# A change to a kernel

A Trainium2 kernel in raw Bass. Each change is traced through the code before it is run; then its result is given, and at the end why.

## The inputs

From the reference program:

~~~python
D_MODEL = 1024
BATCH = 1
SEQ = 256
DEPTH = 1
MEM_LEN = 256
EPS = 1e-6
S5_WIDTH = 512
S5_GROUP = 16
S5_GROUPS = S5_WIDTH // S5_GROUP
S5_STATE = 64
SGU_WIDTH = 1024
SGU_HEADS = 8
SGU_HEAD_DIM = SGU_WIDTH // SGU_HEADS
CHUNK = 128
XATTN_HEADS = 4
XATTN_HEAD_DIM = D_MODEL // XATTN_HEADS
D_FF = ((8 * D_MODEL // 3 + 255) // 256) * 256
OFF_U = S5_WIDTH
OFF_V = OFF_U + SGU_WIDTH
OFF_GA = OFF_V + SGU_WIDTH
OFF_GB = OFF_GA + D_MODEL
IN_COLS = OFF_GB + D_MODEL
DEPTH_2 = 2
GRID_W = 64
CTX_LEN = 256
HEAD_DIM = 64
BRANCH_WIDTH = D_MODEL // 2
FOURIER_GROUP_DIM = 64
FOURIER_GROUPS = BRANCH_WIDTH // FOURIER_GROUP_DIM
CONV_WIDTH = BRANCH_WIDTH
CONV_KERNEL = 31
GQA_Q_HEADS = BRANCH_WIDTH // HEAD_DIM
GQA_GROUP = 4
GQA_KV_HEADS = GQA_Q_HEADS // GQA_GROUP
DIFF_QK_DIM = HEAD_DIM
DIFF_V_DIM = 2 * HEAD_DIM
DIFF_HEADS = BRANCH_WIDTH // DIFF_V_DIM
N_BRANCH = 4
FFN_HIDDEN = -(-8 * D_MODEL // (3 * 256)) * 256
ROPE_BASE = 10000.0
Q_BLOCK = 128
LN_EPS = 1e-5
def setup_inputs(seed=0):
    out = dict(first_inputs(seed))
    for name, value in second_inputs(seed + 1).items():
        if name != "x":
            out[name + "_2"] = value
    return out
def setup_inputs(seed=0):
    import zlib
    import numpy as np
    out = dict(_drawn_inputs(seed))
    spreads = {}
    factors = {'mix_norm_g': 4.762,
     's5_lam_re': 8.0,
     's5_lam_im': 3.506,
     's5_log_step': 3.547,
     's5_b_re': 4.925,
     's5_b_im': 4.935,
     's5_c_re': 4.946,
     's5_c_im': 4.872,
     'sgu_ln_g': 8.0,
     'sgu_ln_b': 8.0,
     'sgu_bias': 7.574,
     'xattn_norm_g': 8.0,
     'mem_norm_g': 8.0,
     'ffn_norm_g': 3.892,
     'norm_mix_2': 8.0,
     'conv_b_2': 8.0,
     'conv_ln_g_2': 8.0,
     'conv_ln_b_2': 8.0,
     'q_norm_2': 8.0,
     'k_norm_2': 8.0,
     'lam_q1_2': 4.222,
     'lam_k1_2': 3.076,
     'lam_q2_2': 3.802,
     'lam_k2_2': 5.47,
     'diff_norm_2': 8.0,
     'norm_ffn_2': 6.851,
     'final_norm_2': 2.904}
    for name, (base, spread) in spreads.items():
        noise = np.random.default_rng([zlib.crc32(name.encode()), seed]).standard_normal(out[name].shape)
        drawn = base * np.exp(spread * noise) if base else spread * noise
        out[name] = __import__('jax').numpy.asarray(drawn.astype(out[name].dtype))
    for name, factor in factors.items():
        out[name] = (out[name] * factor).astype(out[name].dtype)
    return out
~~~

## The kernel

This version passes the check below. Parts that the changes do not touch are left out, as marked.

~~~python
from contextlib import ExitStack
import concourse.bass as bass
from concourse import mybir
import numpy as np
F32 = mybir.dt.float32
F32R = mybir.dt.float32r
ALU = mybir.AluOpType
ACT = mybir.ActivationFunctionType
AX = mybir.AxisListType
P = 128
T = 256
D = 1024
DC = D // P
# ... lines 14 to 16 left out
FC = F // P
# ... lines 18 to 45 left out
def schedule():
    s = [("glu", 1), ("gate_a", 4), ("proj_a", 2), ("gate_b", 4), ("proj_b", 4),
         ("out", 4), ("mem_q", 4), ("mem_o", 4), ("ffn_up", 22), ("ffn_down", 11)]
    for p in ("c0", "x0", "c1", "x1"):
        if p == "c1":
            s += [(p + k, n) for k, n in (("kv", 1), ("dk", 2), ("dv", 2))]
        else:
            s += [(p + k, n) for k, n in (
                ("conv_u", 2), ("conv_g", 2), ("four", 2), ("q", 2), ("kv", 1), ("dq", 2), ("dk", 2), ("dv", 2),
                ("gate0", 4), ("proj0", 2), ("gate1", 4), ("proj1", 2), ("gate3", 4), ("proj3", 2),
                ("gate2", 4), ("proj2", 2), ("out", 4), ("ffn_up", 22), ("ffn_down", 11))]
    return s
ROW_KIND = ("proj_a", "ffn_down")
# ... lines 59 to 65 left out
def _number_units():
    at, uses = 0, [0] * 4
    for name, n in schedule():
        FIRST[name], COUNT[name], BANK_USES[name] = at, n, list(uses)
        at += n
        if name[2:] in BANKS:
            for k, banks in enumerate(BANKS[name[2:]]):
                UNIT_USES[name, k] = [(b, uses[b]) for b in banks]
                uses = [x + (b in banks) for b, x in enumerate(uses)]
# ... lines 75 to 78 left out
        else:
            uses = [x + (n - b + 3) // 4 for b, x in enumerate(uses)]
# ... lines 81 to 83 left out
def early_order():
# ... lines 85 to 87 left out
    for b, n in enumerate((4, 3, 3, 4, 3, 3, 4, 4)):
# ... lines 89 to 94 left out
EARLY_AT = {x: i for i, x in enumerate(EARLY)}
DENSE_AT = {x: i for i, x in enumerate([x for x in EARLY if x[0] != "ada"])}
# ... lines 97 to 101 left out
MID_BEFORE = {("gate_a", 2): (0,), ("proj_a", 1): (1,), ("gate_b", 1): (2,), ("gate_b", 3): (3,), ("proj_b", 2): (4,),
              ("out", 1): (5,), ("norm", 2): (6, 7)}
# ... lines 104 to 106 left out
    def __init__(self, first, turn=0):
        self.first, self.turn = first, turn
# ... lines 109 to 114 left out
def build(nc, t, out, consts):
    ctx = ExitStack()
    with ctx:
        def sb(name, shape, dt=F32):
            return ctx.enter_context(nc.sbuf_tensor(name, shape, dt))
        def sem(name):
            return ctx.enter_context(nc.semaphore(name))
# ... lines 122 to 139 left out
        with over:
            hx = over.enter_context(nc.sbuf_tensor("hx", [P, DC, T], F32))
            hc = over.enter_context(nc.sbuf_tensor("hc", [P, DC, T], F32))
# ... lines 143 to 160 left out
        ones = sb("ones", [P, P])
# ... lines 162 to 225 left out
        STORE = {"mem": dict(k=("c", 0), v=("w", 4096), q=("w", 6144), turned=7168, turned_rest=7680, exp=8192, step=256),
                 "gqa": dict(k=("h", 0), v=("h", 1024), q=("h", 1536), turned_rest=1024, exp=5504, turned=7040, step=512),
                 "diff": dict(k=("h", 0), v=("w", 0), q=("q", 0), turned_rest=1024, exp=5504, turned=7040, step=512)}
        SHARE = {"mem": dict(k=1, q=1, v=1), "gqa": dict(k=4, q=2, v=4), "diff": dict(k=1, q=1, v=1)}
        BUFFERS = {"mem": dict(k=MEM_HEADS, q=2, v=MEM_HEADS), "gqa": dict(k=1, q=2, v=1), "diff": dict(k=2, q=1, v=1)}
        WORDS = {"mem": dict(k=512, q=512, v=512), "gqa": dict(k=512, q=256, v=256), "diff": dict(k=512, q=256, v=512)}
        def kind_of(key):
            return key if key == "mem" else key[2:]
# ... lines 234 to 254 left out
        xaT, xaR, yT = hc[:, 0:4, :], hc[:, 4:8, :], hc[:, 4:8, :]
# ... lines 256 to 263 left out
        M = ctx.enter_context(nc.psum_tensor("M", [P, 4, 512], F32))
# ... lines 265 to 267 left out
        landed = [sem(f"landed{i}") for i in range(RAW)]
        high_ready, rest_ready, unit_done = sem("high_ready"), sem("rest_ready"), sem("unit_done")
        early_done, early_out = sem("early_done"), sem("early_out")
        ident_in, x_in, mem_in, ctx_in, masks_in, rows_in, braw_in, craw_in = [
            sem(x) for x in ("ident_in", "x_in", "mem_in", "ctx_in", "masks_in", "rows_in", "braw_in", "craw_in")]
        params_turned, params_out, tokens_turned, blocks_turned, blocks_out, mod_turned, sgu_turned, sgu_w_out = [
            sem(x) for x in ("params_turned", "params_out", "tokens_turned", "blocks_turned", "blocks_out", "mod_turned",
                             "sgu_turned", "sgu_w_out")]
        s5_pow, n_again_high, n_again = sem("s5_pow"), sem("n_again_high"), sem("n_again")
        x_out, s5_cblk, s5_add, ln_centred = sem("x_out"), sem("s5_cblk"), sem("s5_add"), sem("ln_centred")
        mid_in = [sem(f"mid_in{i}") for i in range(2)]
        fill_in = [sem(f"fill_in{i}") for i in range(2)]
        mid_done, fill_done, late_rows_in = sem("mid_done"), sem("fill_done"), sem("late_rows_in")
        bank_free = [sem(f"bank_free{i}") for i in range(4)]
        consts_in, params_in = sem("consts_in"), sem("params_in")
        sgu_in, dft_in, lam_in = sem("sgu_in"), sem("dft_in"), sem("lam_in")
        flats_set, dve_step, act_step, pool_step = sem("flats_set"), sem("dve_step"), sem("act_step"), sem("pool_step")
        turned, turned_out = sem("turned"), sem("turned_out")
        sq_ready, sum_ready, ms_ready, root_ready, scaled, n_high_ready, n_ready = [
            sem(x) for x in ("sq_ready", "sum_ready", "ms_ready", "root_ready", "scaled", "n_high_ready", "n_ready")]
        ada_row, ada_rows_in, mod_ready = sem("ada_row"), sem("ada_rows_in"), sem("mod_ready")
        silu_ready = sem("silu_ready")
        s5_act_in, s5_act, s5_coef_rows, s5_coef, s5_blk, s5_tab = [
            sem(x) for x in ("s5_act_in", "s5_act", "s5_coef_rows", "s5_coef", "s5_blk", "s5_tab")]
        s5_bt, s5_bu, s5_rot, s5_scan, s5_w, s5_y, s5_yout, xa_ready = [
            sem(x) for x in ("s5_bt", "s5_bu", "s5_rot", "s5_scan", "s5_w", "s5_y", "s5_yout", "xa_ready")]
        gelu_y, branch_ready, glu_sig, merged = [
            sem(x) for x in ("gelu_y", "branch_ready", "glu_sig", "merged")]
        ln_sum, ln_sq, ln_root, ln_ready, sgu_mm, sgu_out, m_split = [
            sem(x) for x in ("ln_sum", "ln_sq", "ln_root", "ln_ready", "sgu_mm", "sgu_out", "m_split")]
        h_ready, q_ready, k_ready, v_ready, scores, neg_max, expd, probs, probs_T, probs_T_high, attended, o_ready = [
            sem(x) for x in ("h_ready", "q_ready", "k_ready", "v_ready", "scores", "neg_max", "expd", "probs",
                             "probs_T", "probs_T_high", "attended", "o_ready")]
        probs_T_rest, op_high, op_rest = sem("probs_T_rest"), sem("op_high"), sem("op_rest")
        up_act, hid_ready = sem("up_act"), sem("hid_ready")
        z_ready, four1, four1c, four2 = sem("z_ready"), sem("four1"), sem("four1c"), sem("four2")
        conv_a, conv_sig, conv_step, conv_st, conv_stc, conv_root, conv_n = [
            sem(x) for x in ("conv_a", "conv_sig", "conv_step", "conv_st", "conv_stc", "conv_root", "conv_n")]
        qk_sq, qk_sum, qk_ms, qk_root, qk_n, qk_rot, d_rot, kd_dup, kd_dupc = [
# ... lines 307 to 312 stand in the diff
        block = ctx.enter_context(nc.Block())
        def col(name, c, n=1):
            return cols[:, COLS[name] + c:COLS[name] + c + n]
        def each_unit(eng, name, body, start=0):
            first, n = FIRST[name] + start, COUNT[name] - start
            turns = 0 if name.endswith("ffn_down") else n // 4
# ... lines 319 to 347 left out
        PASSES = (("c0", 0, 1), ("x0", 0, 0), ("c1", 1, 1), ("x1", 1, 0))
        NORM_H = [1, 2, 3, 4, 5, 6, 8, 7, 10, 9, 11, 12, 13]
        NORM_OF = {"c0": 4, "x0": 7, "c1": 9, "x1": 10}
# ... lines 351 to 356 stand in the diff
        HID_OF = {"": 0, "c0": 1, "x0": 2, "x1": 3}
        DVE_CHUNKS = HC
        CONV_STEPS = HC + DVE_CHUNKS * (TAPS - 1)
        SCALED = [DC * k for k in range(13)]
        NREADY = {k: DC * i for i, k in enumerate((2, 3, 4, 6, 7, 8, 9, 10, 11))}
        NHIGH, NHIGH_EVENTS = {}, {}
        count = 0
        for x in ("yb", "merged", 2, "o_mem", 3, 4, "c0", 6, 7, "x0", 8, 9, 10, "x1", 11):
# ... lines 365 to 378 left out
        FILL = {"mem": (), "diff": (("gate1", 0, 4), ("proj1", 0, 1)),
                "gqa": (("proj1", 1, 2), ("gate3", 0, 4), ("proj3", 0, 2), ("gate2", 0, 2))}
        AHEAD = {"mem": 0, "diff": 0, "gqa": 4}
# ... lines 382 to 391 left out
        def _tasks():
            g = group = head = 0
            for key, heads, maps in [("mem", MEM_HEADS, 1)] + [(p + k, h, n) for p in ("c0", "x0", "x1")
# ... lines 395 to 408 left out
        for key_, v_ in TASKS.items():
            for i_, x_ in enumerate(v_):
                if x_["end"]:
                    END_OF[key_, i_] = x_
        def keys_of(key):
            return (0, T) if key == "mem" else (T, T) if key[0] == "c" else (0, 2 * T)
        def operand(key, what, h):
            k0, nk = keys_of(key)
            kc = slice(k0 // P, (k0 + nk) // P)
            if key == "mem":
# ... lines 419 to 428 left out
        Q_AT = {"mem": (0, 512), "gqa": (3200, 256), "diff": (4480, 256)}
        def split_of(key, what, h):
# ... lines 431 to 435 left out
            if key == "mem" and what != "q":
# ... lines 437 to 445 left out
        def _splits():
            done = 0
            for key, tasks in TASKS.items():
                firsts = {x["h"]: i for i, x in reversed(list(enumerate(tasks)))}
                kind = kind_of(key)
                for at in range(-1, len(tasks)):
                    events = []
                    operands = [(what, h) for what in "kqv" for h in range(0, len(firsts), SHARE[kind][what])]
                    if kind == "mem":
# ... lines 455 to 466 left out
        def rows_to_columns(eng, grp, landed_):
            l, g = grp // 3, grp % 3
            flat_rope = rope[:, :, :].rearrange("p a t -> p (a t)")
            for q in range(4):
                for s in range(2):
                    at = s * 48 + g * 16 + q * 4
                    eng.dma_start(ada_rows[at:at + 4, l, :], flat_rope[32 * q + s:32 * q + s + 1, :]).then_inc(landed_, 16)
# ... lines 474 to 476 left out
        def _(sp):
# ... lines 478 to 481 left out
            for k, name in enumerate(("q_norm_2", "k_norm_2")):
# ... lines 483 to 489 left out
            sp.dma_start(gate[:, :, :].rearrange("p a t -> p (a t)").rearrange("p (a n) -> p a n", a=2),
                         t["mem"][0].rearrange("(a p) n -> p a n", p=P)).then_inc(mem_in, 16)
# ... lines 492 to 508 left out
            for k, name in enumerate(("lam_q1_2", "lam_k1_2", "lam_q2_2", "lam_k2_2")):
# ... lines 510 to 532 left out
            def load(u, src, dst=None):
# ... lines 534 to 539 left out
                if isinstance(u.turn, int) and u.turn == 0:
                    for i in MID_BEHIND_LOAD.get(u.first, ()):
                        load_mid(i)
                    for i in FILL_BEHIND_LOAD.get(u.first, ()):
# ... lines 544 to 570 left out
            load_cols("mem_o", t["w_xo"][0], 0)
            load_ffn("ffn_", t["w_gate"][0], t["w_up"][0], t["w_down"][0])
            for p, l in (("c0", 0), ("x0", 0), ("c1", 1), ("x1", 1)):
# ... lines 574 to 582 left out
                load_cols(p + "dk", w, 2816)
# ... lines 584 to 586 left out
                other = (hx if p == "c0" else hc)[:, :, :].rearrange("p a t -> p (a t)")
                if p != "x1":
                    sp.wait_ge(h_ready, 7 if p == "c0" else 9)
# ... lines 590 to 600 left out
        def _(pool):
            n = [0]
            def link(ins):
                n[0] += 1
                ins.then_inc(pool_step, 1)
                pool.wait_ge(pool_step, n[0])
            nc.gpsimd.memset(ones[:, :], 1.0).then_inc(flats_set, 1)
# ... lines 608 to 610 left out
            for i, c in enumerate(("s5_c_re", "s5_c_im")):
                pool.dma_start(craw[:, i, :, :], t[c].rearrange("o d (n g) c p -> (g c) (o d n) p", g=8)).then_inc(craw_in, 16)
            for i, b in enumerate(("s5_b_re", "s5_b_im")):
# ... lines 614 to 622 left out
            for i, (x, y, op) in enumerate((((cr, 0), (ci, 1), ALU.subtract), ((cr, 1), (ci, 0), ALU.add))):
# ... lines 624 to 630 left out
            def make_table(b):
# ... lines 632 to 646 left out
                    link(nc.gpsimd.tensor_tensor(one, hc_[:, r, :].unsqueeze(2).to_broadcast((P, 16, 16)),
                                                 ls_[:, r, :].unsqueeze(1).to_broadcast((P, 16, 16)), ALU.mult))
                    link(nc.gpsimd.tensor_tensor(s4[:, r], s4[:, r], one, ALU.add))
# ... lines 650 to 668 stand in the diff
            def begin(u, banks):
                pe.wait_ge(rest_ready, u.count(1))
                for b, n in banks:
# ... lines 672 to 676 left out
            def product(dst, wh, wr, xh, xr, first, last, skip=False, weights_move=False):
                ops = ((wh, xh), (wh, xr), (wr, xh)) if not weights_move else ((wh, xh), (wr, xh), (wh, xr))
                for i, (w, x) in enumerate(ops):
                    a, b = (x, w) if weights_move else (w, x)
                    ins = mm(dst, a, b, start=first and i == 0, stop=last and i == 2, skip_group_check=skip)
# ... lines 682 to 703 left out
            def quarter_unit(name, k, q):
# ... lines 705 to 715 left out
                else:
                    wh, wr = parts(u, DC)
                    o, c0 = q // 2, q % 2 * 4
                    for c in range(c0, c0 + 4):
# ... lines 720 to 723 left out
            def whole_units(name, k0, before={}):
                for k in range(k0, COUNT[name]):
                    if k in before:
                        before[k]()
                    for q in range(4):
                        quarter_unit(name, k, q)
            def cols_linear(name, before={}, chunk=None, start=0, xh=n_high, xr=n_rest):
                def one(u, j, k):
                    if isinstance(j, int) and j in before:
                        before[j]()
                    if chunk is not None and u.first == FIRST[name]:
                        first_unit(u, k, name, chunk, xh, xr)
                    else:
                        cols_unit(u, k, name, xh, xr)
                each_unit(pe, name, one, start)
            def rows_linear(name, before={}):
                def one(u, j, k):
                    if j in before:
                        before[j]()
# ... lines 743 to 762 left out
            def acc_linear(name, xh, xr, before={}):
                first, n = FIRST[name], COUNT[name]
                if 0 in before:
                    before[0]()
# ... lines 767 to 771 left out
                for k in range(1, n):
                    if k in before:
                        before[k]()
# ... lines 775 to 782 left out
                    ins.then_inc(done, 1)
            rows2 = gate[:, :, :].rearrange("p a t -> p (a t)").rearrange("p (a n) -> p a n", a=2)
            def keep_busy(n):
# ... lines 786 to 794 stand in the diff
                tasks = TASKS[key]
                nk = keys_of(key)[1]
                exps, (th, tr) = store_of(key)
                def score(x):
# ... lines 799 to 803 left out
                    for i, (q, kk) in enumerate(pairs):
                        ins = product(score_bank[x["g"] % 2][:, 0:nk], qh[q], qr[q], kh[kk], kr[kk], i == 0, i == len(pairs) - 1)
                    ins.then_inc(scores, 1)
                def score_maps(x, y):
# ... lines 808 to 811 left out
                    for i, (qq, kk) in enumerate(((qh, kh), (qr, kh), (qh, kr))):
                        for z in (x, y):
                            (q, k), = parts_of(z["h"], z["map"], z["qt"])
                            ins = mm(score_bank[z["g"] % 2][:, 0:nk], qq[q], kk[k], start=i == 0, stop=i == 2)
                            if i == 2:
                                ins.then_inc(scores, 1)
                def turn(i, x):
# ... lines 819 to 821 left out
                    if i < 4:
                        pe.wait_ge(bank_free[3], after(before, 3))
# ... lines 824 to 849 left out
                for i, x in enumerate(tasks):
# ... lines 851 to 865 left out
            def token_sums(k, bank):
                for c in range(DC):
                    pe.wait_ge(sq_ready, 4 * k + c // 2 + 1)
                    ins = mm(L[:, bank, 0:T], ones[:, :], m[:, c, :], start=c == 0, stop=c == DC - 1)
# ... lines 870 to 876 left out
            def early_cols(x, acts, chunk=None):
                w, bank = early_begin(x)
                if chunk is None:
                    for o in range(2):
                        for c in range(DC):
                            ins = mm(bank[:, o * T:(o + 1) * T], w[:, c, o * P:(o + 1) * P], acts[:, c, :], start=c == 0, stop=c == DC - 1)
                else:
                    for c in range(DC):
                        chunk(c)
                        for o in range(2):
                            ins = mm(bank[:, o * T:(o + 1) * T], w[:, c, o * P:(o + 1) * P], acts[:, c, :],
                                     start=c == 0 and o == 0, stop=c == DC - 1, skip_group_check=True)
                ins.then_inc(early_done, 1)
            def early_rows(x, acts):
                w, bank = early_begin(x)
                for a in range(2):
                    for c in range(DC):
                        ins = mm(bank[:, a * T:(a + 1) * T], acts[:, c, a * P:(a + 1) * P], w[:, c, :], start=c == 0, stop=c == DC - 1)
                ins.then_inc(early_done, 1)
            def modulation(a):
                i, grp, kc = EARLY_AT["ada", a], a // 8, a % 8
# ... lines 898 to 900 left out
                if kc == 0 and grp:
                    pe.wait_ge(ada_row, grp)
                pe.wait_ge(landed[early_slot(i)], 16 * (i // 4 + 1))
                for q in range(4):
                    ins = mm(L[32 * q:32 * q + 2, 2, :], silu_c[:, kc, :], raw[:, early_slot(i), q * 512:(q + 1) * 512],
                             start=kc == 0, stop=kc == 7, skip_group_check=True)
                ins.then_inc(early_done, 1)
            def late_modulation(kc, slot, dst, done):
                for q in range(4):
                    ins = mm(dst[32 * q:32 * q + 2, :], silu_c[:, kc, :], slot[:, q * 512:(q + 1) * 512],
# ... lines 911 to 930 left out
            def s5_in_product(b):
# ... lines 932 to 937 left out
                for r in range(4):
                    x = (xaR if d else xaT)[32 * r:32 * r + 32, c, :]
                    for i in range(2):
                        ins = mm(M[:, r, i * T:(i + 1) * T], BT[32 * r:32 * r + 32, i, 4 * d + c, :], x, start=True, stop=True)
                ins.then_inc(s5_bu, 1)
            def s5_out_product(b):
# ... lines 944 to 949 left out
                for k, (i, z) in enumerate(zip((0, 0, 1, 1), zset[b % 2])):
                    for r in range(4):
                        ins = mm(L[32 * r:32 * r + 32, 3, 0:T], CT[:, i, 4 * d + c, 32 * r:32 * r + 32], z[:, r, :],
# ... lines 953 to 1031 left out
            for b in range(4):
                for h in range(2 * b, 2 * b + 2):
                    for a in range(2):
                        ins = mm(M[:, b, h % 2 * T + a * P:h % 2 * T + (a + 1) * P], zv[:, a, h * P:(h + 1) * P], sgu_wt[:, h, :],
                                 start=True, stop=True)
                ins.then_inc(sgu_mm, 1)
            pe.wait_ge(ada_row, 4)
            pe.wait_ge(s5_yout, 8)
            pe.wait_ge(n_again, 1)
            cols_linear("gate_a", before=mid_hooks("gate_a"))
            pe.wait_ge(branch_ready, 2)
            acc_linear("proj_a", b_high, b_rest, before=mid_hooks("proj_a"))
            cols_linear("gate_b", before=mid_hooks("gate_b"))
            cols_linear("proj_b", before=mid_hooks("proj_b"), chunk=split_chunk(0), xh=yb_high, xr=yb_rest)
            cols_linear("out", before=mid_hooks("out"), chunk=split_chunk(1))
            norm(2, 4)
            mid("norm", 2)
# ... lines 1049 to 1053 left out
            attention("mem", "mem_q",
                      lambda h, mp, qt: [((slice(None), c, slice(qt * P, (qt + 1) * P)), (slice(None), c)) for c in range(2)],
                      lambda h, bank: [(bank[:, d * T:(d + 1) * T], slice(d * P, (d + 1) * P)) for d in range(2)],
                      between=fill, ahead=lambda scores_: cols_linear("mem_q", before={3: scores_}, chunk=normed_chunk(2)))
            def turn_modulation(l, bank):
                pe.wait_ge(ada_rows_in, 16 * 8 * 3)
                if l:
                    pe.wait_ge(late_rows_in, 16 * 8 * 3)
                nc.tensor.transpose(M[:, bank, 0:96], ada_rows[0:96, l, :], ident[0:96, 0:96]).then_inc(mod_turned, 1)
            cols_linear("mem_o", before={1: lambda: turn_modulation(0, 2), 2: lambda: pe.wait_ge(ada_row, ADA_GROUPS)}, chunk=split_chunk(2))
            pe.wait_ge(mod_ready, 1)
# ... lines 1065 to 1071 stand in the diff
                    turn_tokens(rows_m, turned)
                all_hid = FC // 2 * (HID_OF[pre] + 1)
                before = {0: lambda: pe.wait_ge(hid_ready, all_hid - 1), FC // 2 - 1: lambda: pe.wait_ge(hid_ready, all_hid)}
                if next_:
                    before[6] = lambda: norm(next_)
                acc_linear(pre + "ffn_down", hid_high, hid_rest, before=before)
            feed_forward("")
            for num, (p, l, s) in enumerate(PASSES):
                own = 0 if s == 0 else 2
                full = p != "c1"
                nf = FULL_OF.get(p)
                rx = ROPE_OF.get(p)
                first_chunk = normed_chunk(NORM_OF[p])
                def fourier_heads():
                    evacuated(pe, p + "four")
                    pe.wait_ge(root_ready, NORM_OF[p] + (2 if p == "c0" else 1))
                    if nf:
                        pe.wait_ge(kd_dupc, num)
                    for c in range(HC):
                        for a in range(2):
                            ins = mm(M[:, c, a * T:(a + 1) * T], oT[:, c, a * P:(a + 1) * P], dft64[:, :], start=True, stop=True)
                    ins.then_inc(four1, 1)
                def fourier_tokens():
                    pe.wait_ge(dft_in, 16 * (nf + 1))
                    pe.wait_ge(four1c, 4 * (nf + 1))
                    for c in range(HC):
                        for i, (a, k) in enumerate(((0, 0), (0, 1), (1, 0), (1, 1))):
                            ins = mm(M[:, c // 2, c % 2 * T:(c % 2 + 1) * T], y1[:, c, a, k * P:(k + 1) * P], dft256[:, k, a, :],
                                     start=i == 0, stop=i == 3)
                    ins.then_inc(four2, 1)
                def q_sums():
                    evacuated(pe, p + "q")
                    pe.wait_ge(four1c, 4 * (nf + 1))
                    for qt in range(2):
                        for c in range(HC):
                            ins = mm(M[:, 3, 8 * qt + 2 * c:8 * qt + 2 * c + 2], dq[:, c, qt * P:(qt + 1) * P], pair_ones[:, 0:P:HEAD],
                                     start=True, stop=True)
                    ins.then_inc(qn_sum, 1)
                def turn_v():
                    evacuated(pe, p + "kv")
                    if full:
                        pe.wait_ge(qn_root, nf + 1)
                    if rx is not None:
                        pe.wait_ge(d_rot, 4 * rx + 1)
                    for a in range(2):
                        ins = nc.tensor.transpose(M[:, 3, a * P:(a + 1) * P], oT[:, 0, a * P:(a + 1) * P], ident[:, :])
                    ins.then_inc(k_ready, 1)
                def square_sums():
# ... lines 1120 to 1122 left out
                    mm(M[:, 2, 0:T], pair_ones[:, :], t2[:, HC, :], start=True, stop=True).then_inc(qk_sum, 1)
                def swap_halves(src, n, bank):
                    for c in range(n):
                        ins = mm(M[:, bank + c // 2, c % 2 * T:(c % 2 + 1) * T], swap[:, :], src[:, c, :], start=True, stop=True)
                    ins.then_inc(qk_rot, 1)
                def double_k(num, h, dst):
# ... lines 1129 to 1132 left out
                    mm(dst, dup[:, h, :], qk[:, HC, :], start=True, stop=True).then_inc(kd_dup, 1)
# ... lines 1134 to 1140 left out
                def swap_dk():
                    evacuated(pe, p + "dk")
# ... lines 1143 to 1149 left out
                if full:
                    cols_linear(p + "conv_u", chunk=first_chunk)
                    if p == "c0":
                        turn_modulation(1, 1)
                        norm(5)
# ... lines 1155 to 1157 left out
                    cols_linear(p + "conv_g")
                    cols_linear(p + "four")
                    cols_linear(p + "q")
                    fourier_heads()
                    cols_linear(p + "kv")
# ... lines 1163 to 1165 left out
                        swap_q()
                    cols_linear(p + "dq")
                    cols_linear(p + "dk", before={0: lambda: (turn_v(), square_sums())})
# ... lines 1169 to 1175 stand in the diff
                    pe.wait_ge(conv_st, 2 * nf + k)
                    if k == 2:
                        head_read(1)
                    for c in range(HC):
                        ins = mm(M[:, 3, T:2 * T], ones[:, :], src[:, c, :], start=c == 0, stop=c == HC - 1)
# ... lines 1181 to 1183 left out
                def head_sums(c):
                    pe.wait_ge(on_sq, 4 * nf + c + 2)
                    head_read(4 if c else 3)
                    for i in range(2):
                        ins = mm(M[:, 3, i * T:(i + 1) * T], ones[:, :], acc[:, c + i, :], start=True, stop=True)
# ... lines 1189 to 1193 left out
                if rx is not None:
                    cols_linear(p + "gate0", before={0: swap_dq, 1: swap_dk, 2: swap_k})
                    whole_units(p + "proj0", 0)
                    pe.wait_ge(d_rot, 4 * rx + 4)
                else:
                    cols_linear(p + "gate0")
# ... lines 1200 to 1214 left out
                cols_linear(p + "out", chunk=split_chunk(3 + nf))
                feed_forward(p)
            norm(12)
# ... lines 1218 to 1225 left out
        def _(act):
            A = nc.scalar.activation
            def linear(name, one, beside={}, start=0):
                def step(u, j, k):
                    ahead_high(act, u, UNITS)
                    if one is not None:
                        act.wait_ge(unit_done, u.count(1))
                        ins = one(j, k, u)
                        if ins is not None:
                            ins.then_inc(bank_free[k % 4], 1)
                    if isinstance(j, int) and j in beside:
                        beside[j]()
                each_unit(act, name, step, start)
            def out_to(name, dst, func=ACT.Copy, scale=1.0, beside={}, start=0):
                linear(name, lambda j, k, u: A(dst[:, 2 * j:2 * j + 2, :].rearrange("p a t -> p (a t)"), L[:, k % 4, :], func,
                                               scale=scale), beside, start)
# ... lines 1242 to 1253 stand in the diff
            def root_of(k):
                if k < 2:
                    act.wait_ge(ms_ready, k + 1)
                    A(rstd[:, :], rstd[:, :], ACT.Sqrt).then_inc(root_ready, 1)
                else:
                    act.wait_ge(sum_ready, k + 1)
                    act.wait_ge(scaled, SCALED[k])
                    A(rstd[:, :], M[:, 0, 0:T], ACT.Sqrt, scale=1.0 / D, bias=flat[:, 2:3]).then_inc(root_ready, 1)
            def highs_of(k, shift, c0=0, c1=DC):
                if k >= 4:
                    act.wait_ge(mod_ready, 2 if k >= 9 else 1)
# ... lines 1265 to 1272 stand in the diff
            def split_high_of(src, sem_, base, scale=1.0, b0=0, b1=4, dst=n_high):
                for b in range(b0, b1):
# ... lines 1275 to 1288 left out
            def attention(key, beside={}, ahead=None):
# ... lines 1290 to 1292 left out
                def split(at, only=None):
# ... lines 1294 to 1318 left out
                if ahead is None:
                    split(-1)
                    exponentials(0, tasks[0])
                else:
                    ahead(lambda h: split(-1, h), lambda: exponentials(0, tasks[0]))
                if kind_of(key) == "diff":
                    ahead_high(act, Unit(FIRST[fill_units(key)[0][0]]), UNITS)
                for i, x in enumerate(tasks):
                    split(i)
# ... lines 1328 to 1353 left out
            for b in range(4):
                act.wait_ge(tokens_turned, b + 1)
                A(m[:, 2 * b:2 * b + 2, :].rearrange("p a t -> p (a t)"), M[:, b, :], ACT.Square).then_inc(sq_ready, 1)
# ... lines 1357 to 1360 left out
            root_of(0)
            act.wait_ge(sum_ready, 1)
            for b in range(4):
                act.wait_ge(tokens_turned, 4 + b + 1)
                A(memT[:, 2 * b:2 * b + 2, :].rearrange("p a t -> p (a t)"), M[:, b, :], ACT.Copy)
                A(m[:, 2 * b:2 * b + 2, :].rearrange("p a t -> p (a t)"), M[:, b, :], ACT.Square).then_inc(sq_ready, 1)
# ... lines 1367 to 1372 left out
            for i, name in enumerate(("c_2", "c_ctx_2")):
                ins = A(silu_c[:, :, i], col(name, 0, DC), ACT.Silu)
            ins.then_inc(silu_ready, 1)
            def ada_out(grp, src):
                if grp:
                    act.wait_ge(ada_rows_in, 16 * 8 * min(grp, 3))
                if grp > 3:
                    act.wait_ge(late_rows_in, 16 * 8 * (grp - 3))
# ... lines 1381 to 1383 left out
                act.wait_ge(act_step, 4 * (grp + 1))
                act.sem_inc(ada_row, 1)
            def early(x):
                name, k = x
                if name == "ada":
                    if k % 8 == 7 and k < 31:
                        act.wait_ge(early_done, EARLY_AT[x] + 1)
                        ada_out(k // 8, L[:, 2, :])
                        rows_to_columns(act, k // 8, ada_rows_in)
# ... lines 1393 to 1415 left out
            root_of(1)
# ... lines 1417 to 1469 left out
            out_to("gate_b", gate, ACT.Sigmoid, beside={1: lambda: split_high_of(zu, sgu_out, 0, dst=yb_high)})
            def merged_high(b):
                multiplied(act, "gate_b")
# ... lines 1473 to 1479 stand in the diff
            def mem_q_out(split, first):
                def rounded(j):
                    act.wait_ge(bank_free[j], after("mem_q", j))
                    split(j)
                out_to("mem_q", zu, scale=float(D // MEM_HEADS) ** -0.5,
                       beside={0: lambda: rounded(0), 1: lambda: rounded(1), 2: lambda: (rounded(2), first()), 3: lambda: rounded(3)})
            attention("mem", ahead=mem_q_out)
            multiplied(act, "mem_q")
# ... lines 1488 to 1494 stand in the diff
                    act.wait_ge(n_ready, NREADY[3] + DC)
                    act.dma_start(rows_m, t["ctx_2"][0].rearrange("(a p) n -> p a n", p=P)).then_inc(ctx_in, 16)
                base = FC // 2 * HID_OF[pre]
# ... lines 1498 to 1509 left out
                first, n = FIRST[pre + "ffn_up"], COUNT[pre + "ffn_up"]
# ... lines 1511 to 1526 left out
                    step(Unit(first + j), j, j % 4)
                k = NEXT_NORM.get(pre)
# ... lines 1529 to 1535 stand in the diff
            shift_of = {NORM_OF[p]: (lambda c, l=l, s=s: mod[:, l, s * 48 + c:s * 48 + c + 1]) for p, l, s in PASSES}
            feed_forward("", hx, lambda c: flat[:, 0:1])
            for num, (p, l, s) in enumerate(PASSES):
                h = hc if s else hx
                own = 2 if s else 0
                full, nf, rx = p != "c1", FULL_OF.get(p), ROPE_OF.get(p)
# ... lines 1542 to 1552 left out
                if p == "c0":
                    act.wait_ge(late_rows_in, 16 * 8 * 3)
                    act.dma_start(rope[:, :, :], consts["rope"].rearrange("p (a t) -> p a t", a=2)).then_inc(consts_in, 16)
                if full:
# ... lines 1557 to 1559 left out
                    beside = {0: lambda: squares_of(5, hx), 1: lambda: root_of(5)} if p == "c0" else {}
# ... lines 1561 to 1572 left out
                linear(p + "kv", kv_out, {0: q_roots if full else lambda: squares_of(10, hx)})
# ... lines 1574 to 1586 left out
                beside = {0: roots} if full else {0: lambda: root_of(10), 1: squares}
                if s:
                    linear(p + "dk", lambda j, k, u: A(kdT[:, 2 * j:2 * j + 2, kk:kk + T],
                                                       L[:, k % 4, :].rearrange("p (a t) -> p a t", a=2), ACT.Copy), beside)
                else:
                    out_to(p + "dk", t1, beside=beside)
# ... lines 1593 to 1640 left out
                A(b_high[:, :, :], og, ACT.Copy).then_inc(z_ready, 1)
                unit_ended(p + "gate2", 2)
                unit_ended(p + "gate2", 3)
# ... lines 1644 to 1652 stand in the diff
                act.dma_start(out[0, a * P:(a + 1) * P, half * HALF:(half + 1) * HALF],
                              gate[:, 2 * b:2 * b + 2, :].rearrange("p a t -> p (a t)")).then_inc(stored, 16)
            act.wait_ge(stored, 16 * 4)
        @block.vector
        def _(dve):
            V = nc.vector
            n = [0]
            def link(ins):
                n[0] += 1
                ins.then_inc(dve_step, 1)
                dve.wait_ge(dve_step, n[0])
            def linear(name, one=None, beside={}, start=0, until={}):
                def step(u, j, k):
                    ahead_rest(dve, u, UNITS)
                    if isinstance(j, int) and j in until:
                        until[j]()
                    if one is not None:
                        dve.wait_ge(unit_done, u.count(1))
                        one(j, k, u)
                    if isinstance(j, int) and j in beside:
                        beside[j]()
                each_unit(dve, name, step, start)
# ... lines 1675 to 1680 left out
            def scale_chunks(h, gain, c0=0, c1=DC, dst=None, root=None):
                for c in range(c0, c1):
                    scale_chunk(h, gain, c, dst, root)
            def rest_chunk(k, shift, c):
                dve.wait_ge(n_high_ready, NHIGH[k] + c + 1)
                V.scalar_tensor_tensor(n_rest[:, c, :], m[:, c, :], shift(c), n_high[:, c, :].bitcast(F32),
                                       ALU.add, ALU.subtract).then_inc(n_ready, 1)
            def rest_chunks(k, shift, c0=0, c1=DC):
                for c in range(c0, c1):
                    rest_chunk(k, shift, c)
            def norm(k, h, gain, shift, split=True, dst=None):
                inverse_root(k)
                if not split:
                    scale_chunks(h, gain, dst=dst)
                    return
                norm_chunks(k, h, gain, shift)
            def norm_chunks(k, h, gain, shift):
                for c in range(DC + 2):
                    if c < DC:
                        scale_chunk(h, gain, c)
                    if c >= 2:
                        rest_chunk(k, shift, c - 2)
# ... lines 1703 to 1710 left out
            def n_split(src, count, scale=None, b0=0, b1=4, to_high=n_high, to_rest=n_rest):
                for b in range(b0, b1):
# ... lines 1713 to 1718 left out
            def merge_unit(name, k):
# ... lines 1720 to 1722 left out
                for x, (bank, used) in enumerate(UNIT_USES[name, k]):
# ... lines 1724 to 1764 left out
            def attention(key, out_of, negl=None, beside={}, ahead=None):
# ... lines 1766 to 1803 left out
                for i, x in enumerate(tasks):
# ... lines 1805 to 1847 left out
            for b in range(4):
                dve.wait_ge(sq_ready, b + 1)
                V.tensor_copy(hx[:, 2 * b:2 * b + 2, :].rearrange("p a t -> p (a t)"), M[:, b, :]).then_inc(x_out, 1)
# ... lines 1851 to 1882 left out
            scale_chunks(hx, lambda c: col("mix_norm_g", c), dst=n_x, root=L[:, 1, 0:T])
# ... lines 1884 to 2040 left out
            attention("mem", lambda h, bank: V.tensor_copy(o_mem[:, 2 * h:2 * h + 2, :].rearrange("p a t -> p (a t)"), bank),
                      ahead=lambda first: linear("mem_q", beside={2: first}))
# ... lines 2043 to 2207 left out
                linear(p + "dk", beside={0: lambda: (v_out(), mean_squares(), fourier_split(), taps(18, 1)), 1: lambda: taps(19, 2)})
# ... lines 2209 to 2309 left out
~~~

## The check

Each version is built for the chip and then run in the instruction-level simulator with its race detector on. The run must end, and the outputs must be finite and agree with the reference within bounds. A version can fail by a data race, a semaphore race, a deadlock, NaN or inf, wrong values, a read of memory that it has not written, or a refusal by the build. The simulator fills memory that was never written with NaN and refuses most reads of bytes that still belong to an earlier tile.

## Change 1, to the kernel above

~~~diff
--- before.py
+++ after.py
@@ -307,6 +307,7 @@
             sem(x) for x in ("qk_sq", "qk_sum", "qk_ms", "qk_root", "qk_n", "qk_rot", "d_rot",
                              "kd_dup", "kd_dupc")]
         qn_sum, qn_root = sem("qn_sum"), sem("qn_root")
+        sq_added = sem("sq_added")
         on_sq, on_sum, on_ms, on_root = sem("on_sq"), sem("on_sum"), sem("on_ms"), sem("on_root")
         lam_dot, lam_exp = sem("lam_dot"), sem("lam_exp")
         stored, spilled, restored = sem("stored"), sem("spilled"), sem("restored")
@@ -351,6 +352,8 @@
         FFN_NORM = {"": 3, "c0": 6, "x0": 8, "x1": 11}
         BEFORE_NORM = {2: "out", 3: "mem_o", 5: "ffn_down", 6: "c0out", 8: "x0out", 10: "x0ffn_down", 11: "x1out",
                        12: "x1ffn_down"}
+        OPEN_NORMS = (2, 3, 6, 8, 11)
+        NORMS_BEHIND = {"mem": (3, 4, 5), "c0gqa": (6, 7), "x0gqa": (8, 9, 10), "x1gqa": (11,)}
         NEXT_NORM = {"": 4, "c0": 7, "x0": 9}
         FULL_OF = {"c0": 0, "x0": 1, "x1": 2}
         ROPE_OF = {"x0": 0, "x1": 1}
@@ -650,19 +653,29 @@
                 pool.sem_inc(s5_tab, 1)
             for b in range(1, 8):
                 make_table(b)
-            for grp in (3, 4):
-                pool.wait_ge(ada_row, grp + 1)
-                rows_to_columns(pool, grp, late_rows_in)
+            def add_squares(k):
+                first = m[:, 0:2, :].rearrange("p a t -> p (a t)")
+                for b in (1, 2) if k in OPEN_NORMS else (1, 2, 3):
+                    pool.wait_ge(sq_ready, 4 * k + b + 1)
+                    link(nc.gpsimd.tensor_tensor(first, first, m[:, 2 * b:2 * b + 2, :].rearrange("p a t -> p (a t)"), ALU.add))
+                nc.gpsimd.tensor_tensor(m[:, 0, :], m[:, 0, :], m[:, 1, :], ALU.add).then_inc(sq_added, 1)
+            pool.wait_ge(ada_row, 4)
+            rows_to_columns(pool, 3, late_rows_in)
+            add_squares(2)
+            pool.wait_ge(ada_row, 5)
+            rows_to_columns(pool, 4, late_rows_in)
             for key in TASKS:
-                if key == "c0diff":
-                    pool.wait_ge(ada_row, 6)
-                    rows_to_columns(pool, 5, late_rows_in)
                 for at in range(-1, len(TASKS[key])):
                     for what, h, _, done in SPLITS[key, at]:
                         src = operand(key, what, h)
                         high, rest = split_of(key, what, h)
                         pool.wait_ge(op_high, done)
                         nc.gpsimd.tensor_tensor(rest, src, high.bitcast(F32), ALU.subtract).then_inc(op_rest, 1)
+                if key == "mem":
+                    pool.wait_ge(ada_row, 6)
+                    rows_to_columns(pool, 5, late_rows_in)
+                for k in NORMS_BEHIND.get(key, ()):
+                    add_squares(k)
         @block.tensor
         def _(pe):
             mm = nc.tensor.matmul
@@ -786,9 +799,17 @@
                 for _ in range(n):
                     mm(M[:, 1, 0:T], ones[:, :], dft64[:, :], start=True, stop=True)
             def norm(k, spare=0):
-                for c in range(DC):
-                    pe.wait_ge(sq_ready, 4 * k + c // 2 + 1)
-                    ins = mm(M[:, 0, 0:T], ones[:, :], m[:, c, :], start=c == 0, stop=c == DC - 1)
+                if k in OPEN_NORMS or k == 12:
+                    added = () if k == 12 else (0,)
+                    chunks = added + tuple(range(DC) if k == 12 else (6, 7))
+                else:
+                    added = chunks = (0,)
+                for i, c in enumerate(chunks):
+                    if c in added:
+                        pe.wait_ge(sq_added, k - 1)
+                    else:
+                        pe.wait_ge(sq_ready, 4 * k + c // 2 + 1)
+                    ins = mm(M[:, 0, 0:T], ones[:, :], m[:, c, :], start=i == 0, stop=i == len(chunks) - 1)
                 ins.then_inc(sum_ready, 1)
                 keep_busy(spare)
             def attention(key, before, parts_of, values_of, beside={}, clear={}, between=None, ahead=None):
@@ -1065,7 +1086,7 @@
             rows_m = m[:, :, :].rearrange("p a t -> p (a t)").rearrange("p (a n) -> p a n", a=2)
             def feed_forward(pre):
                 k, next_ = FFN_NORM[pre], NEXT_NORM.get(pre)
-                norm(k, 8)
+                norm(k, 7)
                 cols_linear(pre + "ffn_up", chunk=normed_chunk(k))
                 if pre == "":
                     pe.wait_ge(ctx_in, 16)
@@ -1169,7 +1190,7 @@
                     rows_linear(p + "dv")
                 else:
                     cols_linear(p + "kv", chunk=first_chunk)
-                    cols_linear(p + "dk", before={0: lambda: norm(10), 1: turn_v})
+                    cols_linear(p + "dk", before={1: lambda: (norm(10), turn_v())})
                     rows_linear(p + "dv", before={1: square_sums})
                     continue
                 def conv_sums(k, src):
@@ -1242,12 +1263,12 @@
             def rows_to(name, dst, func=ACT.Copy, beside={}):
                 linear(name, lambda j, k, u: A(dst[:, :, j * T:(j + 1) * T], L[:, k % 4, :].rearrange("p (a n) -> p a n", a=2), func),
                        beside)
-            def squares_of(k, h):
+            def squares_of(k, h, b0=0, b1=4):
                 if k in (7, 9):
                     act.wait_ge(restored, 16 if k == 7 else 32)
                 if k not in BEFORE_NORM:
                     act.wait_ge(h_ready, NORM_H[k])
-                for b in range(4):
+                for b in range(b0, b1):
                     if k in BEFORE_NORM:
                         act.wait_ge(bank_free[b], after(BEFORE_NORM[k], b))
                     A(m[:, 2 * b:2 * b + 2, :], h[:, 2 * b:2 * b + 2, :], ACT.Square).then_inc(sq_ready, 1)
@@ -1265,8 +1286,10 @@
                 for c in range(c0, c1):
                     act.wait_ge(scaled, SCALED[k] + c + 1)
                     A(n_high[:, c, :], m[:, c, :], ACT.Identity, bias=shift(c)).then_inc(n_high_ready, 1)
-            def norm(k, h, shift, split=True):
-                squares_of(k, h)
+            def linear_squared(name, k, h):
+                linear(name, None, {b + 1: (lambda b=b: squares_of(k, h, b, b + 1)) for b in range(3)})
+            def norm(k, h, shift, split=True, b0=3):
+                squares_of(k, h, b0)
                 root_of(k)
                 if split:
                     highs_of(k, shift)
@@ -1473,7 +1496,7 @@
                 split_high_of(m, merged, 4, b0=b, b1=b + 1)
             linear("proj_b", None, {b + 1: (lambda b=b: merged_high(b)) for b in range(3)})
             merged_high(3)
-            linear("out", None)
+            linear_squared("out", 2, hx)
             norm(2, hx, lambda c: flat[:, 0:1])
             act.wait_ge(mid_done, 8)
             ada_out(4, M[:, 2, :])
@@ -1488,7 +1511,7 @@
             split_high_of(o_mem, o_ready, 0)
             act.wait_ge(fill_done, 8)
             ada_out(5, L[:, 2, :])
-            linear("mem_o", None)
+            linear_squared("mem_o", 3, hx)
             def feed_forward(pre, h, shift):
                 norm(FFN_NORM[pre], h, shift)
                 if pre == "":
@@ -1529,7 +1552,7 @@
                 if k is None:
                     linear(pre + "ffn_down", None)
                 else:
-                    linear(pre + "ffn_down", None, {5: lambda: squares_of(k, hx if pre == "c0" else hc), 6: lambda: root_of(k),
+                    linear(pre + "ffn_down", None, {4: lambda: squares_of(k, hx if pre == "c0" else hc), 6: lambda: root_of(k),
                                                     7: lambda: highs_of(k, shift_of[k], 0, 4),
                                                     8: lambda: highs_of(k, shift_of[k], 4, DC)})
             rows_m = m[:, :, :].rearrange("p a t -> p (a t)").rearrange("p (a n) -> p a n", a=2)
@@ -1644,9 +1667,9 @@
                 unit_ended(p + "proj2", 0)
                 unit_ended(p + "proj2", 1, more=False)
                 split_high_of(m, merged, 8 + 16 * nf + 12, 0.5)
-                linear(p + "out", None)
+                linear_squared(p + "out", FFN_NORM[p], h)
                 feed_forward(p, h, lambda c: mod[:, l, s * 48 + 24 + c:s * 48 + 25 + c])
-            norm(12, hx, None, split=False)
+            norm(12, hx, None, split=False, b0=0)
             for b in range(4):
                 half, a = b // 2, b % 2
                 act.wait_ge(turned_out, b + 1)
~~~

### Trace

1. Diff in order.
 - New semaphore `sq_added`; tables `OPEN_NORMS` (2, 3, 6, 8, 11) and `NORMS_BEHIND`.
 - Pool: `add_squares(k)` folds `m[:,2b:2b+2]` into `m[:,0:2]`, then `m[:,1]` into `m[:,0]`. The transfers for groups 3, 4, 5 move around it.
 - PE `norm`: chunks (0,6,7), (0,) or all eight, into `M[:,0,0:T]`.
 - `norm(k, 7)` replaces 8 spare products; `norm(10)` moves from unit 0 to unit 1 of `c1dk`.
 - ACT: `squares_of` takes a block range; `linear_squared` does blocks 0..2 during out, mem_o and `p+"out"`; `norm` does block 3; norm 12 keeps all four. `ffn_down` squares move from step 5 to step 4.

2. Do the `sq_added` counts match? PE waits `k - 1`: norm 2 waits 1, norm 6 waits 5, norm 11 waits 10. Pool adds once each for 2; then 3, 4, 5; 6, 7; 8, 9, 10; 11. After norm k the total is k-1. Norm 12 has `added = ()` and Pool does nothing for it. One incrementing engine, rising thresholds: each wait has one meaning.

3. Do the `sq_ready` counts match? Each norm still gives four. Norm 2: blocks 0, 1, 2 beside units 1, 2, 3, then `squares_of(2, h, 3)`: events 9..12. Pool waits 4*2+1+1 = 10 and 11, PE waits 8+3+1 = 12 for chunks 6 and 7. Norm 7 is closed: Pool waits 30, 31, 32. Norm 12: PE waits 49..52, and ACT makes 49..52 with `b0=0`. These numbers agree. `rstd` and sum counts are unchanged, as each norm still raises `sum_ready` once.

4. Are the sums whole? Open: chunk 0 holds 0..5 after Pool, plus 6 and 7. Closed: Pool folds blocks 1, 2, 3 into 0. `start=i == 0` and `stop=i == len(chunks) - 1`; with one chunk both are set. For norm 12 i equals c. Nothing is lost or counted twice.

5. Does Pool race with itself or with others on `m`? Every add but the last goes through `link`, which waits `pool_step`; the last raises `sq_added` on itself. Operands cover the same 128 partitions, so each Q7 core reads only its own lanes, and the waits cover completion anyway. SBUF only, fp32, legal on GpSimd.
 In an open norm ACT writes `m[:,6:8]` while Pool reads `m[:,2:6]` and writes `m[:,0:2]`: disjoint. PE reads chunk 0 after `sq_added`. DVE overwrites `m` by `scale_chunk` only after the root, whose ACT instruction waits `sum_ready`, raised by the last product, which followed `sq_added`. Pool reads precede that increment through the link waits.

6. Does an early square overwrite live `m`? Before "out", `m` holds the merged product, read by ACT in `split_high_of(m, merged, ...)` and by the DVE rest split. Block 0 waits `bank_free[0]` at `after("out", 0)`, which follows `out` unit 0; that unit is contracted over all split chunks (`chunk=split_chunk(1)`), so every rest subtraction precedes it. The same reasoning covers `c0out`, `x0out` and `x1out`. The residual block is also guarded: its bank is freed after evacuation, the same wait as before the change.

7. Can ACT block on itself inside `linear_squared`? Step j runs `ahead_high` for unit j first, then waits for evacuation of unit j-1. Unit 0 needs weights prepared no later than step 0. At j=3 the wait is on unit 2. Four units use each bank once, so `after(name, b)` is unit b. PE's hook for mid group 5 before unit 1 depends on a load; the load table is hidden, but `proj_b` had the same pattern with `merged_high`. No cycle appears.

8. Is Pool's order compatible? Pool waits `ada_row` 4, which PE also requires before gate_a, so it is met early. Then `add_squares(2)`: ACT squares norm 2 before `ada_out(4, ...)`, which gives `ada_row` 5. Good order.
 Next mem splits, then `ada_row` 6, given by `ada_out(5, ...)` after ACT's attention and before mem_o squares. Then norms 3, 4, 5: mem_o, `ffn_down`, and c0 beside the first units. `FILL` places gate1 under diff and gate2 under gqa, so gqa is the later attention; norms 6, 7 follow `c0gqa`, before `x0diff`. Norms 8, 9, 10 follow `x0gqa`; 10 is in c1, before x1's splits, and c1 has no tasks. Norm 11 comes last. No split is needed before a norm placed ahead of it.

9. Group 5's transfer now starts ahead of mem_o. It writes `ada_rows` with l = 5//3 = 1; `turn_modulation(0, 2)` reads l = 0. `turn_modulation(1, 1)` still waits `late_rows_in` at 384, three groups of 8 transfers at 16. Its source `rope` row is replaced by ACT's `rope` transfer only after the same 384.

10. `norm(10)` before `c1dk` unit 1. ACT's `root_of(10)` is beside step 0, after `unit_done` for dk unit 0. PE finishes unit 0, then waits `sq_added` 9, given by squares beside `c1kv`, then sums. ACT's root was already behind unit 0 before the change, so any DVE wait on `root_ready` 11 was too. Unit 1's weights are not needed by `norm(10)`. `turn_v` writes bank 3, the norm bank 0: no overlap.

11. `ffn_down` squares at step 4: norm 4 waits `h_ready` 5, norm 7 waits `restored` 16, norm 9 waits 32. Could these be produced only after ACT passes step 4? The DVE increments and the SP restore position are left out, so this cannot be decided; nothing printed ties them to step 5. PE's `norm(next_)` stays before unit 6 and ACT's root at 6, so the new Pool work sits between them with no loop: PE holds no unit ACT needs for steps 4 or 5. As for `m`, `h_ready` 5 marks the transposed context as taken out of `rows_m`, the guard the square had already.

12. `keep_busy(7)` drops one product into `M[:,1,0:T]`, with no increment on it. PE's norm still starts writing bank 0 behind at least the first square event, since `sq_added` is later than it. No ordering lost there.

13. Weighing: no failure found. The riskiest access is Pool's in-place write of `m[:,0:2]` between ACT squares and PE's product; `pe.wait_ge(sq_added, k - 1)` with matching counts closes it. The residual doubt is the hidden producers behind the step 4 move. The forecast is a pass.

Verdict before the run: it passes the check (chance of passing: 83 in 100).

### Result

The version passed the check. It also gave the right result on a Trainium2 chip.

## Why change 1 passed

A near version deadlocked:

~~~text
DeadlockException: Deadlock detected!
simulate(): machine quiescent with 18 timeline(s) still parked — deadlock:
  Core 0: PL waits for ACT, ACT waits for PL.
  The program has branches, so an instruction said to be still to come may never run.
  Core 0: PL is stuck at I-1056 (TensorTensor, kernel.py:660): sq_ready (Sem154) is 20 and must be >= 22. ACT I-16432 (Activation, kernel.py:1274) would add 1, 
~~~

From that version to this one:

~~~diff
--- before.py
+++ after.py
@@ -666,7 +666,4 @@
             rows_to_columns(pool, 4, late_rows_in)
             for key in TASKS:
-                if key == "c0diff":
-                    pool.wait_ge(ada_row, 6)
-                    rows_to_columns(pool, 5, late_rows_in)
                 for at in range(-1, len(TASKS[key])):
                     for what, h, _, done in SPLITS[key, at]:
@@ -675,4 +672,7 @@
                         pool.wait_ge(op_high, done)
                         nc.gpsimd.tensor_tensor(rest, src, high.bitcast(F32), ALU.subtract).then_inc(op_rest, 1)
+                if key == "mem":
+                    pool.wait_ge(ada_row, 6)
+                    rows_to_columns(pool, 5, late_rows_in)
                 for k in NORMS_BEHIND.get(key, ()):
                     add_squares(k)
~~~

Pool works its queue in code order, so the last modulation transfer must come before any add that needs squares ACT makes only after that transfer. In c0, ACT runs `act.wait_ge(late_rows_in, 16 * 8 * 3)` before building `beside` with `squares_of(5, hx)`. That 384 needs Pool's groups 3, 4 and 5, 128 each. Here `if key == "mem":` issues `rows_to_columns(pool, 5, late_rows_in)` before `NORMS_BEHIND["mem"]` = (3, 4, 5).

The near version issued it only at `c0diff`, after `add_squares(5)`. Its first add there waits for 4*5+1+1 = 22, and the message shows `sq_ready` at 20, the five norms 0 to 4 at four each. ACT was likely parked on `late_rows_in` at 256; the message names the ACT and Pool cycle but not that semaphore.

The new place makes no cycle of its own. `ada_row` 6 comes from `ada_out(5, L[:, 2, :])`, which needs `late_rows_in` 16 * 8 * 2 = 256 from groups 3 and 4, both issued earlier, and it precedes `linear_squared("mem_o", 3, hx)`. The rule is read from the code; the message confirms the count.

The trace in hindsight. The forecast was right. Step 8 decided it, by placing group 5's transfer after the mem splits and before norms 3, 4 and 5. Step 9 quoted the 384 wait, but only for `turn_modulation(1, 1)` and to guard the `rope` row; neither step said that the squares of norm 5 stand behind that wait, so the sharpest deadlock risk was closed by a correct order rather than by its reason. Step 6 rested on unprinted chunk code, step 7 on the hidden load table, and step 11 left the producers of `h_ready` and `restored` open. The pass shows that the step 4 move does not hang and that no race was reported in the simulated run.

To carry over. When new waiting work is placed on an in-order queue, check whether the engine that feeds it first waits for something issued later on that same queue, here the DMA counted by `late_rows_in`.
